# A change to a kernel

A Trainium2 kernel in Tile. Each change is traced through the code before it is run; then its result is given, and at the end why.

## The inputs

From the reference program:

~~~python
D_MODEL = 1024
BATCH = 1
SEQ = 1024
DEPTH = 1
SSM_D_INNER = D_MODEL
SSM_HEAD_DIM = 64
SSM_HEADS = SSM_D_INNER // SSM_HEAD_DIM
SSM_GROUPS = 4
SSM_D_STATE = 128
SSM_CONV = 4
SSM_CHUNK = 128
SSM_CONV_DIM = SSM_D_INNER + 2 * SSM_GROUPS * SSM_D_STATE
SB_HEAD_DIM = 128
SB_HEADS = 4
SB_QBLK = 128
NSA_HEAD_DIM = 64
NSA_Q_HEADS = 8
NSA_KV_HEADS = 2
CMP_STRIDE = 16
CMP_LEN = 2 * CMP_STRIDE
SEL_BLOCK = 64
N_SEL = 8
WINDOW = 512
NSA_QBLK = 32
D_FF = 11 * D_MODEL // 4
FFN_CONV = 3
NORM_EPS = 1e-6
NEG = -1e30
BIG = 1e30
IN_SPLIT_SIZES = (SSM_D_INNER, SSM_CONV_DIM, SSM_HEADS, 3 * SB_HEADS * SB_HEAD_DIM,
                  NSA_Q_HEADS * NSA_HEAD_DIM, 6 * NSA_KV_HEADS * NSA_HEAD_DIM, 3 * NSA_Q_HEADS, 3 * D_MODEL)
D_IN = sum(IN_SPLIT_SIZES)
kernel_name = "hybrid_ssd_stickbreak_nsa_block"
~~~

The reference program's inputs, by name, type and shape:

~~~text
x: float32 [1, 1024, 1024]
pre_mix_norm: float32 [1, 1024]
w_in: float32 [1, 1024, 9000]
ssm_conv_w: float32 [1, 4, 2048]
ssm_conv_b: float32 [1, 2048]
ssm_dt_bias: float32 [1, 16]
ssm_a_log: float32 [1, 16]
ssm_d: float32 [1, 16]
ssm_norm: float32 [1, 1024]
cmp_pos_k: float32 [1, 32, 64]
cmp_w1_k: float32 [1, 2048, 64]
cmp_w2_k: float32 [1, 64, 64]
cmp_pos_v: float32 [1, 32, 64]
cmp_w1_v: float32 [1, 2048, 64]
cmp_w2_v: float32 [1, 64, 64]
w_br_ssm: float32 [1, 1024, 1024]
w_br_sb: float32 [1, 512, 1024]
w_br_nsa: float32 [1, 512, 1024]
w_out: float32 [1, 1024, 1024]
post_mix_norm: float32 [1, 1024]
pre_ffn_norm: float32 [1, 1024]
ffn_w_up: float32 [1, 1024, 5632]
ffn_conv_w: float32 [1, 3, 5632]
ffn_conv_b: float32 [1, 5632]
ffn_w_down: float32 [1, 2816, 1024]
post_ffn_norm: float32 [1, 1024]
~~~

## The kernel

This version passes the check below. Parts that the changes do not touch are left out, as marked.

~~~python
import itertools
from contextlib import ExitStack, nullcontext
import numpy as np
import concourse.bass as bass
import concourse.tile as tile
from concourse import mybir
from concourse._compat import with_exitstack
F32 = mybir.dt.float32
R32 = mybir.dt.float32r
BF = mybir.dt.bfloat16
AF = mybir.ActivationFunctionType
OP = mybir.AluOpType
# ... lines 13 to 15 left out
T = 1024
# ... lines 17 to 75 left out
    def units(w, cols, width=128):
        w = w[:, cols]
        k = w.shape[0] // 128
        u = w.shape[1] // width
        return np.ascontiguousarray(
            w.reshape(k, 128, u, width).transpose(2, 1, 0, 3).reshape(u, 128, k * width))
    def per_channel(v):
        v = v.reshape(-1, v.shape[-1] // 128, 128) if v.ndim > 1 else v.reshape(1, -1, 128)
        return v.transpose(2, 1, 0).reshape(128, -1)
    g = {k: np.asarray(v) for k, v in a.items()}
    x = g.pop("x")[0]
    g = {k: v[0] for k, v in g.items()}
    w = g["w_in"]
    ar = np.arange
    XB, SB, NQ, NK, NG, MG, DT = 1024, 3088, 4624, 5136, 5904, 5928, 3072
    cols = [NK + ar(128), NK + 128 + ar(128)]
    for h in range(4):
        cols += [SB + 512 * s + 128 * h + ar(128) for s in range(3)]
    for q in range(4):
        cols += [XB + 256 * q + ar(256), XB + 1024 + 128 * q + ar(128), XB + 1536 + 128 * q + ar(128),
                 256 * q + ar(256)]
    cols += [MG + ar(3072)]
    wfm = units(w, np.concatenate(cols))
    tm = np.concatenate([NQ + ar(512), NK + 256 + ar(128), NK + 512 + ar(128), NK + 384 + ar(128),
                         NK + 640 + ar(128), DT + ar(16), NG + ar(24)])
    out = {}
    for i, (c0, c1) in enumerate(TM_CHUNKS):
        u = w[:, tm[c0:c1]].reshape(4, 2, 128, c1 - c0).transpose(0, 2, 1, 3)
        out[f"wtm{i}"] = np.ascontiguousarray(u.reshape(4, 128, 2 * (c1 - c0)))
    xorder = np.concatenate([np.r_[2 * q:2 * q + 2, 8 + q, 12 + q] for q in range(4)])
    ch = (xorder[:, None] * 128 + ar(128)).reshape(-1)
    forder = np.stack([ar(NFF), NFF + ar(NFF)], 1).reshape(-1)
    fch = (forder[:, None] * 128 + ar(128)).reshape(-1)
    pv = np.concatenate([
        per_channel(g["pre_mix_norm"]), per_channel(g["pre_ffn_norm"]), per_channel(g["ssm_norm"]),
        per_channel(np.repeat(g["ssm_d"], 64)), per_channel(g["ssm_conv_w"][:, ch]),
        per_channel(g["ssm_conv_b"][ch]), per_channel(g["ffn_conv_w"][:, fch]),
        per_channel(g["ffn_conv_b"][fch]), per_channel(g["post_mix_norm"]),
        per_channel(g["post_ffn_norm"])], axis=1)
    assert pv.shape == (128, PV_N)
    up = g["ffn_w_up"]
    dn = g["ffn_w_down"]
    dns = [units(dn[c * 128:(c + n) * 128], ar(DM)) for c, n in DOWN]
    dns7 = [np.ascontiguousarray(dn[c * 128:(c + 4) * 128].reshape(2, 2, 128, 2, 2, 2, 128)
                                 .transpose(3, 5, 2, 1, 4, 0, 6).reshape(2, 2, 128, 1024)) for c in DOWN7]
    out.update(
        xT=np.ascontiguousarray(x.T), wfm=wfm, pv=np.ascontiguousarray(pv),
        hv=np.ascontiguousarray(np.stack([g["ssm_dt_bias"], g["ssm_a_log"]])),
        pos=np.ascontiguousarray(np.tile(np.stack([g["cmp_pos_k"], g["cmp_pos_v"]]).transpose(2, 0, 1), (2, 1, 1))
                                 .reshape(128, 64)),
        w1=np.ascontiguousarray(np.stack([g["cmp_w1_k"], g["cmp_w1_v"]]).reshape(2, 16, 2, 64, 64)
                                .transpose(0, 2, 3, 1, 4).reshape(2, 128, 1024)),
        w2=np.ascontiguousarray(np.stack([g["cmp_w2_k"], g["cmp_w2_v"]])),
        wb_ssm=units(g["w_br_ssm"], ar(DM)), wb_sb=units(g["w_br_sb"], ar(DM)),
        wb_nsa=units(g["w_br_nsa"], ar(DM)), wo=units(g["w_out"], ar(DM)),
        wup=units(up, fch), **{f"wdn{i}": d for i, d in enumerate(dns)},
        **{f"wds{i}": d for i, d in enumerate(dns7)})
    return out
TM_CHUNKS = [(0, 256), (256, 512), (512, 768), (768, 1064)]
DOWN7 = [6, 10, 14, 18]
DOWN = [(0, 2), (2, 4)]
LAST = [(0, 512), (512, 768), (768, 1024)]
START_GATES = 1
N_GATES = 12
SB_GATES = (12, 14, 16, 18, 22, 24)
SB_LATE = 24
SB_BACK = 3
NSA_FILL = (2, 0)
NSA_SLOTS = 10
NSA_START = 13
NSA_LAG = 3
NSA_EARLY = 0
NSA_AHEAD = 3, 2
NSA_SWITCH = (10, 2)
MM_LAG = 3
SB_FILL = (2.2, 2.2, 2.2, 2)
SSD_AT = (0, 1, 8, 9)
SSD_AHEAD = 6
SSD_FROM = 1
SSD_FILL = 2, 2
# ... lines 156 to 162 stand in the diff
U1_BUFS = 2
SNAPS = 6
OSQ = 6
ORDER7 = (1, 2, 6, 7, 5, 4, 3)
N_FIRST = 4
SB_SLO = 1
SB_WLO = 0
O_POOL = (0, 2)
H_POOL = (0, 1, 3, 5)
T_POOL = (range(8), (0, 1, 2))
T_AT = 3
@with_exitstack
def trunk(ctx: ExitStack, tc: tile.TileContext, A: dict, outT: bass.AP, dbg=None):
    nc = tc.nc
    act = nc.scalar.activation
    V, P = nc.vector, nc.gpsimd
    in_order = [False]
    def pe(f):
        def g(*a, **k):
            i = f(*a, **k)
            return tc.keep_in_program_order(i) if in_order[0] else i
        return g
    mm, tr = pe(nc.tensor.matmul), pe(nc.tensor.transpose)
    def fl(ap):
        return ap.bitcast(F32)
    cp = ctx.enter_context(tc.tile_pool(name="const", reuse_waits="tile", bufs=1))
    dram = ctx.enter_context(tc.tile_pool(name="scratch", reuse_waits="tile", bufs=1, space=DRAM))
    wp = ctx.enter_context(tc.tile_pool(name="w", reuse_waits="tile", bufs=1))
    TABLE = "natural_log_exp_and_others"
    nc.scalar.preload_act_table_set(TABLE)
    mixers = ExitStack()
    tp = mixers.enter_context(tc.tile_pool(name="tables", side="right", reuse_waits="tile", bufs=1))
    tab = tp.tile([128, C_N], F32, name="tab")
    pv = cp.tile([128, PV_N], F32, name="pv")
    ones = cp.tile([128, 128], F32, name="ones")
    V.memset(ones, 1.0)
    eps = cp.tile([128, 1], F32, name="eps")
    V.memset(eps, EPS)
    ident = cp.tile([128, 128], F32, name="ident")
    tri_i = tab[:, C_TI:C_TI + 128]
    rtab = tp.tile([128, 256], R32, name="rtab")
    tri_s_r, neg_tri_r = [rtab[:, 128 * i:128 * (i + 1)] for i in range(2)]
    sb_mask = tab[:, C_SM:C_SM + 256]
    def rsqrt_mean(r, v, ps, n):
        act(r, ps, AF.Ln, scale=1.0 / n, bias=eps)
        V.tensor_scalar(v, ps, 1.0 / n, EPS, op0=OP.mult, op1=OP.add)
        act(r, r, AF.Exp, scale=-0.5)
        V.tensor_tensor(v, v, r, op=OP.mult)
        V.scalar_tensor_tensor(v, v, -0.5, r, op0=OP.mult, op1=OP.mult)
        return V.scalar_tensor_tensor(r, v, 1.5, r, op0=OP.add, op1=OP.mult)
    def sigmoid(dst, src):
        act(dst, src, AF.Exp, scale=-1.0)
        act(dst, dst, AF.Ln, bias=1.0)
        act(dst, dst, AF.Exp, scale=-1.0)
    def pvc(base, i, n=1):
        return pv[:, base + i:base + i + n]
    scr = {}
    def scratch(name, shape):
        scr[name] = dram.tile(shape, F32, name=name, tag=name)
        return scr[name]
    y_d = scratch("y_d", [16 * 128, T])
    yl_d = scratch("yl_d", [4 * 128, T])
    g_d = scratch("g_d", [24 * 128, T])
    x1_d = scratch("x1_d", [DM, T])
    if dbg is not None:
        dbg.update(scr)
    def load_w(src, n, tiles=None, raw=None):
        if raw is None:
            raw = wp.tile([128, n], F32, name="wraw", bufs=2)
        nc.sync.dma_start(raw, src)
        hi, lo = tiles or (wp.tile([128, n], R32, name="whi", bufs=2), wp.tile([128, n], R32, name="wlo", bufs=2))
        act(hi, raw, AF.Copy)
        w = n if tiles else 256
        for c in range(0, n, w):
            s = slice(c, c + w)
            (V if tiles else P).tensor_tensor(lo[:, s], raw[:, s], fl(hi[:, s]), op=OP.subtract)
        return hi, lo
    def fm_unit(pool, w, rhs, nk, halves=(0, 1)):
        hi, lo = w
        out = []
        for h in halves:
            ps = pool.tile([128, 512], F32, name="dense", tag="dense")
            for k in range(nk):
                s = slice(k * 128, (k + 1) * 128)
                for a, b in ((hi, 0), (hi, 1), (lo, 0)):
                    mm(ps, a[:, s], rhs(k, h)[b], start=k == 0 and a is hi and b == 0, stop=k == nk - 1 and a is lo)
            out.append(ps)
        return out
    def half_unit(pool, w, rhs, nk, h, out):
        ps = pool.tile([128, 512], F32, name="dense", tag="dense")
        out.append(ps)
        hi, lo = w
        for k in range(nk):
            s = slice(k * 128, (k + 1) * 128)
            for a, b in ((hi, 0), (hi, 1), (lo, 0)):
                mm(ps, a[:, s], rhs(k, h)[b], start=k == 0 and a is hi and b == 0, stop=k == nk - 1 and a is lo)
            yield
    def hs(h):
        return slice(h * 512, (h + 1) * 512)
    def conv(o, h, ps, taps, bias, halo):
        n = len(taps) - 1
        act(o, ps, AF.Identity, bias=bias, scale=taps[0])
        if h == 0:
            V.tensor_copy(halo[:, :n], ps[:, 512 - n:])
        for d in range(1, n + 1):
            V.scalar_tensor_tensor(o[:, d:], ps[:, :512 - d], taps[d], o[:, d:], op0=OP.mult, op1=OP.add)
            if h == 1:
                V.scalar_tensor_tensor(o[:, :d], halo[:, n - d:n], taps[d], o[:, :d], op0=OP.mult, op1=OP.add)
    st1 = ctx.enter_context(ExitStack())
    hx = ExitStack()
    hp = hx.enter_context(tc.tile_pool(name="hT", reuse_waits="tile", bufs=1))
    h_hi = hp.tile([128, 8, T], R32, name="h_hi")
    h_lo = hp.tile([128, 8, T], R32, name="h_lo")
    psd = st1.enter_context(tc.tile_pool(name="psd", reuse_waits="tile", bufs=2, space=PSUM))
    psa = st1.enter_context(tc.tile_pool(name="psa", reuse_waits="tile", bufs=1, space=PSUM))
    def h_rhs(k, h):
        s = slice(h * 512, (h + 1) * 512)
        return h_hi[:, k, s], h_lo[:, k, s]
    PS_BUFS = dict(s=2, t=2, o=1, b=1)
    def ps_(tag, dt=F32):
        return psa.tile([128, 512], dt, name="ps_" + tag, tag=tag, bufs=PS_BUFS[tag])
    def ps_s():
        return ps_("s")
    def ps_t():
        return ps_("t")
    def ps_o():
        return ps_("o")
    def ps_b(dt=F32):
        return ps_("b", dt)
    def ps_tb():
# ... lines 293 to 310 stand in the diff
    def load_tm(ci, pool):
        return [tm_part(ci, p, P, pool) for p in range(4)]
    def tm_products(ps, ci, ws, t, k):
        n = TM_CHUNKS[ci][1] - TM_CHUNKS[ci][0]
        hi, lo = ws[k // 2]
        s = slice((k % 2) * n, (k % 2 + 1) * n)
        ts = slice(t * 128, (t + 1) * 128)
# ... lines 318 to 324 stand in the diff
    nc.scalar.dma_start(pv, A["pv"])
    nc.scalar.dma_start(ident, A["c_tab"][:, 0:128])
    for h in range(2):
        for k in range(8):
            x = x_t(F32)
            nc.sync.dma_start(x, A["xT"][k * 128:(k + 1) * 128, hs(h)])
            xs[h].append(x)
            if h == 0 and k in (1, 3, 5):
                tm0.append(tm_part(0, k // 2 + 1, V, tmw))
    nc.sync.dma_start(tab, A["c_tab"][:, 128:])
    V.tensor_copy(rtab, tab[:, C_TS:C_TS + 256])
    factor = []
    def first_half(h, tiles):
        ss = n1p.tile([128, 512], F32, name="ss", bufs=2)
        for k in range(8):
            x, hi = xs[h][k], h_hi[:, k, hs(h)]
            act(hi, x, AF.Copy, scale=pre[:, k:k + 1])
            V.scalar_tensor_tensor(h_lo[:, k, hs(h)], x, pre[:, k:k + 1], fl(hi), op0=OP.mult, op1=OP.subtract)
            if k == 0:
                act(ss, x, AF.Square)
            else:
                sq = n1p.tile([128, 512], F32, name="sq", bufs=2)
# ... lines 347 to 352 stand in the diff
                for m, ps in enumerate(pss):
                    tm_products(ps, 0, tm0, 4 * h + n + m, k)
            yield pss
        yield ss
    def ps_d():
        return psd.tile([128, 512], F32, name="dense", tag="dense")
    def norm(h, ss):
        ps = ps_d()
        for n in range(4):
            mm(ps[:, n:n + 1], ss[:, n * 128:(n + 1) * 128], ones[:, 0:1], start=True, stop=True)
        rt, rq = [n1p.tile([128, 4], F32, name=f"r{n}", bufs=2) for n in "tq"]
        factor.append(rsqrt_mean(rt, ps[:, 4:8], ps[:, 0:4], DM))
        V.tensor_scalar(rq, rt, 0.125, None, op0=OP.mult)
        rb = n1p.tile([128, 4, 128], F32, name="rb")
        act(rb, rt[:, :, None].to_broadcast([128, 4, 128]), AF.Copy)
        r = ps_b()
        for n in range(4):
# ... lines 370 to 376 stand in the diff
        for k in range(8):
# ... lines 378 to 384 stand in the diff
        for n, ps in enumerate(itertools.chain(*pss)):
# ... lines 386 to 399 stand in the diff
        for h in range(2):
            ps, = fm_unit(psd, w, h_rhs, 8, halves=(h,))
            evict(h, ps)
            yield
    def fine_steps(u, evict):
        w = load_w(A["wfm"][u], 1024)
        for h in range(2):
            out = []
            yield from half_unit(psd, w, h_rhs, 8, h, out)
            evict(h, out[0])
    class Fill:
        def __init__(self, *gens):
            self.g = itertools.chain(*gens)
        def take(self, n):
            for _ in itertools.islice(self.g, n):
                pass
        def rest(self):
            for _ in self.g:
                pass
    turn = [0]
    def weights7(wx, src0, src1, n):
        raws = []
        for m, src in enumerate((src0, src1)):
            raw = (wx if turn[0] % 3 == 2 else wp).tile([128, 1024], F32, name="wraw", bufs=1 + (turn[0] % 3 < 2))[:, :2 * n]
            turn[0] += 1
            nc.sync.dma_start(raw, src)
            raws.append(raw)
        a11, a12, a21, a22 = [r[:, s] for r in raws for s in (slice(0, n), slice(n, 2 * n))]
        whi, wlo = [wp.tile([128, 1024], R32, name=f"w{x}", bufs=2)[:, :2 * n] for x in ("hi", "lo")]
        ahi, alo = [wx.tile([128, 512], R32, name=f"a{x}", bufs=1)[:, :n] for x in ("hi", "lo")]
        act(whi, raws[0], AF.Copy)
        P.tensor_tensor(wlo, raws[0], fl(whi), op=OP.subtract)
        f31, f24 = [wx.tile([128, 1024], F32, name=f"uf{x}", bufs=1)[:, :2 * n] for x in range(2)]
        (h31, l31), (h24, l24) = [[wx.tile([128, 1024], R32, name=f"u{x}")[:, :2 * n] for x in ("hi", "lo")]
                                  for _ in range(2)]
        u3, u1, u2, u4 = [x[:, s] for x in (f31, f24) for s in (slice(0, n), slice(n, 2 * n))]
        P.tensor_tensor(u1, a21, a22, op=OP.add)
        P.tensor_tensor(u2, u1, a11, op=OP.add)
        P.tensor_tensor(u4, u2, a12, op=OP.add)
        act(h24, f24, AF.Copy)
        P.tensor_tensor(l24, f24, fl(h24), op=OP.subtract)
        P.tensor_tensor(u3, a11, a21, op=OP.add)
        act(h31, f31, AF.Copy)
        P.tensor_tensor(l31, f31, fl(h31), op=OP.subtract)
        act(ahi, a22, AF.Copy)
        P.tensor_tensor(alo, a22, fl(ahi), op=OP.subtract)
        lo, up = slice(0, n), slice(n, 2 * n)
        return {1: (whi[:, lo], wlo[:, lo]), 2: (whi[:, up], wlo[:, up]), 3: (h24[:, up], l24[:, up]),
                4: (ahi, alo), 5: (h31[:, up], l31[:, up]), 6: (h24[:, lo], l24[:, lo]), 7: (h31[:, lo], l31[:, lo])}
    def product(ps, w, rhs, q, first):
        hi, lo = w[q]
        for k, b in enumerate(rhs[q]):
            s = slice(k * 128, (k + 1) * 128)
            for n, (x, y) in enumerate(((hi, b[0]), (hi, b[1]), (lo, b[0]))):
                mm(ps, x[:, s], y, start=first and k == 0 and n == 0, stop=k == len(rhs[q]) - 1 and n == 2,
                   skip_group_check=True)
    def combos(b11, b12, b21, b22, eng):
        eng.tensor_tensor(b22, b12, b22, op=OP.subtract)
        eng.tensor_tensor(b12, b11, b12, op=OP.subtract)
        eng.tensor_tensor(b11, b22, b11, op=OP.subtract)
        eng.tensor_tensor(b21, b11, b21, op=OP.add)
    gp = hx.enter_context(tc.tile_pool(name="gp", reuse_waits="tile", bufs=2))
    def gates(j0, j1, steps=unit_steps):
        for j in range(j0, j1):
            def evict(h, ps):
                e = gp.tile([128, 512], F32, name="gate_e")
                sigmoid(e, ps)
                nc.sync.dma_start(g_d[j * 128:(j + 1) * 128, hs(h)], e)
# ... lines 468 to 475 stand in the diff
            combos(*b, V)
            for q, n, h in ((1, 0, 0), (2, 4, 0), (3, 4, 1)):
                rhs[q][k] = h_rhs(k + n, h)
            for q, t in zip((6, 5, 4, 7), b):
                rhs[q][k] = t
        for q in (6, 7, 5, 4):
            for k in range(4):
                t, hi, lo = rhs[q][k], x_t(), x_t()
                act(hi, t, AF.Copy)
                V.tensor_tensor(lo, t, fl(hi), op=OP.subtract)
                rhs[q][k] = hi, lo
        Fill(gates(0, START_GATES)).rest()
        def snap(ps):
            t = x_t(F32)
            act(t, ps, AF.Copy)
            return t
        for q, m in itertools.product(range(4), (0, 2, 1)):
            u0 = 6 * q + 2 * m
            halos = [ev.tile([128, 4], F32, name="halo", bufs=4) for _ in range(2)]
            def evict(n, h, ps):
                o = ev.tile([128, 512], F32, name="o")
                if m < 2:
                    cu = q * 4 + 2 * m + n
                    conv(o, h, ps, [pvc(PV_CW, 4 * cu + 3 - d) for d in range(4)], pvc(PV_CB, cu), halos[n])
                act(o, o if m < 2 else ps, AF.Silu)
                nc.sync.dma_start(s_d[(u0 + n) * 128:(u0 + n + 1) * 128, hs(h)], o)
            w = weights7(wx, A["wfm"][U_SSM + u0], A["wfm"][U_SSM + u0 + 1], 512)
            x, y, z, v = ps_d(), ps_s(), ps_t(), (ps_o, ps_b)[m % 2]()
            product(x, w, rhs, 1, True)
            s1 = snap(x)
            product(y, w, rhs, 2, True)
            V.tensor_tensor(y, y, s1, op=OP.add)
            evict(0, 0, y)
            product(x, w, rhs, 6, False)
            s2 = snap(x)
            product(z, w, rhs, 7, True)
            product(x, w, rhs, 5, False)
            s3 = snap(x)
            product(v, w, rhs, 4, True)
            V.tensor_tensor(s2, z, s2, op=OP.subtract)
            V.tensor_tensor(v, v, s2, op=OP.add)
            evict(1, 0, v)
            V.tensor_tensor(z, z, s3, op=OP.subtract)
            evict(1, 1, z)
            product(x, w, rhs, 3, False)
            evict(0, 1, x)
    ssm_units()
    tc.keep_in_program_order(nc.scalar.preload_act_table_set(TABLE))
    early.close()
    both = ExitStack()
    keep = both.enter_context(tc.tile_pool(name="keep", side="right", reuse_waits="tile", bufs=1))
    dte = keep.tile([128, 2, 8, 16], F32, name="dte")
    dta = keep.tile([128, 8, 16], F32, name="dta")
    acu = keep.tile([128, 8, 16], F32, name="acu")
    eac = keep.tile([128, 8, 16], F32, name="eac")
    eend = keep.tile([128, 8, 16], F32, name="eend")
    ac_d = dram.tile([3, 8, 16, 128], BF, name="ac_d", tag="ac_d")
    sel = keep.tile([24, 8], BF, name="sel")
    V.tensor_tensor(sel, ident[0:24, 0:8], ident[0:24, 8:16], op=OP.add)
    V.tensor_tensor(sel, sel, ident[0:24, 16:24], op=OP.add)
    ident_b = keep.tile([128, 128], BF, name="ident_b")
    V.tensor_copy(ident_b, ident)
    mask_d = keep.tile([128, 128], BF, name="mask_d")
    V.tensor_copy(mask_d, tab[:, C_MD:C_MD + 128])
    nsa = ExitStack()
    nsa_stage(nc, tc, nsa, locals())
    nsa.close()
    hd = both.enter_context(tc.tile_pool(name="sb_ssd", side="right", reuse_waits="tile", bufs=2))
    def row_t(dt=F32):
        return hd.tile([128, 512], dt, name="row", bufs=26)
    def ssm_rows(q, ns, row=row_t, halves=(0, 1)):
        for h, n in itertools.product(halves, ns):
            r = ssm[q].setdefault(n, [])
            assert len(r) == h
            r.append(row())
            nc.sync.dma_start(r[h], s_d[(6 * q + n) * 128:(6 * q + n + 1) * 128, hs(h)])
    ssm = [{} for _ in range(4)]
    sb = ExitStack()
    sb_stage(nc, tc, sb, locals())
    sb.close()
    hx.close()
    st2 = ExitStack()
    lop = st2.enter_context(tc.tile_pool(name="lo", reuse_waits="tile", bufs=1))
    third = both.enter_context(tc.tile_pool(name="third", side="right", reuse_waits="tile", bufs=2))
    def third_t(dt=F32):
        return third.tile([128, 512], dt, name="third", bufs=16)
    def lo_t(dt=R32):
        return lop.tile([128, 512], dt, name="lo", bufs=16)
# ... lines 564 to 572 left out
def nsa_stage(nc, tc, es, env):
    E = L(env)
    A, act, V, P, mm, tr, fl = E.A, E.act, E.V, E.P, E.mm, E.tr, E.fl
    ident, ps_s, ps_t, ps_o, ps_b, ps_tb = E.ident, E.ps_s, E.ps_t, E.ps_o, E.ps_b, E.ps_tb
    kp = es.enter_context(tc.tile_pool(name="nsa_k", reuse_waits="tile", bufs=1))
    V_hi = kp.tile([128, 8, 2, 2, 65], R32, name="V_hi")
    V_lo = kp.tile([128, 8, 2, 2, 65], R32, name="V_lo")
# ... lines 580 to 595 left out
    tmw = start.enter_context(tc.tile_pool(name="tm_w2", side="right", reuse_waits="tile", bufs=1))
    early = ExitStack()
    wk = early.enter_context(tc.tile_pool(name="nsa_w", side="right", reuse_waits="tile", bufs=1))
    ks_ = ExitStack()
    kt = ks_.enter_context(tc.tile_pool(name="nsa_kt", side="right", reuse_waits="tile", bufs=1))
# ... lines 601 to 611 left out
    ck = ck_.enter_context(tc.tile_pool(name="cmp", reuse_waits="tile", bufs=1))
# ... lines 613 to 615 left out
    for s in range(2):
# ... lines 617 to 622 left out
        def evict(h, ps):
            for b, g, q in itertools.product(range(2), range(2), range(2)):
# ... lines 625 to 627 left out
        for _ in E.unit_steps(E.U_CMP + s, evict):
# ... lines 629 to 636 left out
        pt = ps_b()
# ... lines 638 to 642 left out
        pk = ps_b()
# ... lines 644 to 655 left out
    kg = es.enter_context(tc.tile_pool(name="nsa_kg", reuse_waits="tile", bufs=1))
    K1 = [kg.tile([128, T], R32, name=f"K1_{a}") for a in range(2)]
    K2 = [kg.tile([128, T], R32, name=f"K2_{a}") for a in range(2)]
    kx_ = ExitStack()
    kx = kx_.enter_context(tc.tile_pool(name="nsa_kx", reuse_waits="tile", bufs=1))
# ... lines 661 to 665 left out
    def keys(g):
        for a in range(2):
            k1, k2 = (K1[a], K2[a]) if g == 0 else (kx.tile([64, T], R32, name="k1"), kx.tile([128, T], R32, name="k2"))
            for c in range(2):
                p = ps_s()
# ... lines 671 to 685 left out
    E.token_major(2, E.load_tm(2, tmw), ev_keys)
# ... lines 687 to 690 left out
    E.token_major(3, E.load_tm(3, tmw), ev_values)
# ... lines 692 to 707 left out
    early.close()
    start.close()
    wk = es.enter_context(tc.tile_pool(name="nsa_q", reuse_waits="tile", bufs=2))
# ... lines 711 to 713 left out
    def compressed(g, i):
# ... lines 715 to 719 left out
        pq = ps_b()
# ... lines 721 to 725 left out
        ps = pq[:, 256:]
# ... lines 727 to 732 left out
        V.tensor_tensor(ps, ps, bias, op=OP.add)
# ... lines 734 to 762 left out
        pt = ps_b()
# ... lines 764 to 776 left out
        Q1 = wk.tile([128, 512], R32, name="Q1", bufs=4)
        Q2 = wk.tile([128, 512], R32, name="Q2", bufs=4)
        p1 = ps_b()
# ... lines 780 to 786 left out
        p2 = ps_b(BF)
# ... lines 788 to 791 left out
    def maxima(g, i):
# ... lines 793 to 796 left out
        for h in range(4):
            for a in range(2):
                lo, hi = k0s[a] * 128, (i + 1) * 128
                parts = [(lo, hi)] if hi - lo <= 512 else [(lo, lo + (hi - lo) // 256 * 128),
                                                          (lo + (hi - lo) // 256 * 128, hi)]
                for n, (c0, c1) in enumerate(parts):
                    pm = ps_t()
# ... lines 804 to 814 left out
        pz = ps_t()
        p3 = pz[:, :256].bitcast(BF)
        m = pz[:, 256:264].rearrange("p (h a) -> p h a", a=2)
        V.tensor_reduce(m, mx, axis=AX, op=OP.max)
# ... lines 819 to 827 left out
    def attend():
        run = []
        def score(g, i, a, kb):
            Q1, Q2, _ = res[g, i]
            pz = ps_s()
# ... lines 833 to 843 left out
            hi = wk.tile([128, 512], R32, name="wT_hi", bufs=W_BUFS[1])
            lo = wk.tile([128, 512], R32, name="wT_lo", bufs=W_BUFS[2])
# ... lines 846 to 849 left out
        def value(w, g, i, a, kb):
# ... lines 851 to 857 left out
            if kb == i:
                oT = wk.tile([128, 512], F32, name="oT", bufs=2)
                act(oT[:65], po[0][:65], AF.Copy)
                later.append((1, lambda: merge(oT, g, i, a)))
        def merge(oT, g, i, a):
            y = res[g, i][2]
            pb = ps_s()
# ... lines 865 to 867 left out
            f = wk.tile([128, 4], F32, name="of")
# ... lines 869 to 872 left out
            if a == 1:
                later.append((2, lambda: finish(g, i, y)))
        def finish(g, i, y):
            pt = ps_s()
# ... lines 877 to 884 left out
        while True:
# ... lines 886 to 888 left out
            wait.append(b and (score(*b), *b))
# ... lines 890 to 900 left out
    next(att)
    slot = [0]
    class Stream:
        def __init__(self, make, ok):
            self.make, self.ok, self.g, self.done, self.at = make, ok, None, 0, 0
        def step(self, n, m=0):
# ... lines 907 to 910 left out
            if next(self.g, 0) == 0:
# ... lines 912 to 919 left out
    for n in range(-2, 17):
# ... lines 921 to 925 left out
        slots = NSA_START if n < 0 else NSA_LAG + 6 if n == 16 else max(NSA_SLOTS - (n in (8, 9)), nb + (nb in (10, 11)))
        it = iter(blocks)
        blocks = [next(it) if (m + 1) * nb // slots > m * nb // slots else None for m in range(slots)]
# ... lines 929 to 931 left out
        for m, b in enumerate(blocks):
# ... lines 933 to 941 left out
            next(att)
# ... lines 943 to 950 left out
    ps = ps_b()
# ... lines 952 to 971 left out
def sb_stage(nc, tc, es, env):
    E = L(env)
    A, act, V, P, mm, tr, fl = E.A, E.act, E.V, E.P, E.mm, E.tr, E.fl
    ident, ps_s, ps_t, ps_o, ps_b = E.ident, E.ps_s, E.ps_t, E.ps_o, E.ps_b
    row_t = E.row_t
    wks = [es.enter_context(tc.tile_pool(name=f"sb_w{c}", reuse_waits="tile", bufs=2)) for c in range(2)]
    def project(h, res):
        res.extend([row_t(R32) for _ in range(2)] for _ in range(6))
# ... lines 980 to 996 left out
            pt = E.psd.tile([128, 512], F32, name="dense", tag="dense")
# ... lines 998 to 1002 left out
        for n, ev in enumerate((ev_q, ev_k, ev_v)):
            yield from E.fine_steps(E.U_SB + 3 * h + n, ev)
    def chain(h, c, ps_z, ps_out, q_hi, q_lo, k_hi, k_lo, v_hi, v_lo):
# ... lines 1006 to 1034 left out
        def carry(kb):
# ... lines 1036 to 1041 left out
            s_hi = tl("s_hi", R32)
            s_lo = tl("s_lo", R32)
# ... lines 1044 to 1047 left out
        def value(kb):
# ... lines 1049 to 1053 left out
            w_hi = tl("w_hi", R32)
            w_lo = tl("w_lo", R32)
# ... lines 1056 to 1060 left out
            last.append(i)
# ... lines 1062 to 1066 left out
        y_hi, y_lo = tl("w_hi", R32), tl("w_lo", R32)
        act(y_hi, po, AF.Copy)
        V.tensor_tensor(y_lo, po, fl(y_hi), op=OP.subtract)
# ... lines 1070 to 1072 left out
    def attend(h, fill, late, *qkv):
        gens = [chain(h, 1, ps_s, ps_o, *qkv), chain(h, 0, ps_t, ps_b, *qkv)]
        n = m = i = 0
        while gens:
            for x in list(gens):
                if len(gens) == 2 and x is gens[1] and n % 2:
                    continue
                if next(x, 0) == 0:
# ... lines 1081 to 1103 left out
def ssd_stage(nc, tc, es, env):
    E = L(env)
    A, act, V, P, mm, tr, fl = E.A, E.act, E.V, E.P, E.mm, E.tr, E.fl
    ident, ps_s, ps_t, ps_o, ps_b, pvc = E.ident, E.ps_s, E.ps_t, E.ps_o, E.ps_b, E.pvc
    y1p = es.enter_context(tc.tile_pool(name="ssd_y1", reuse_waits="tile", bufs=1))
    wk = es.enter_context(tc.tile_pool(name="ssd_w", reuse_waits="tile", bufs=2))
    yb = [es.enter_context(tc.tile_pool(name="ssd_y0", reuse_waits="tile", bufs=1)), y1p]
# ... lines 1111 to 1116 left out
    def scan(q, x0, x1, B, C):
        xs = x0, x1
        first_ce = ce_t()
        states = []
        hs = slice(4 * q, 4 * q + 4)
        ac = acs[q]
        def front(c):
# ... lines 1124 to 1131 left out
            act_marks.append(act(df, df, AF.Exp, scale=-1.0))
# ... lines 1133 to 1137 left out
            pt = ps_t()
            for n in range(2):
                tr(pt[:, n * 128:(n + 1) * 128], xs[n][h][:, cs], ident)
            tr(pt[:, 256:384], B[h][:, cs], ident)
            mm(pt[:, 384:512], B[h][:, cs], C[h][:, cs], start=True, stop=True)
            if c == 0:
                states.append(wk.tile([128, 4, 64], F32, name="state"))
# ... lines 1145 to 1148 left out
            V.tensor_tensor(xd, pt[:, None, :256].rearrange("p a (h d) -> p a h d", h=4).to_broadcast([128, 2, 4, 64]),
                            E.dte[:, :, c, hs, None].to_broadcast([128, 2, 4, 64]), op=OP.mult)
            dve_marks.append(V.tensor_tensor(dec, dec, Bc[:, 1:2, :].to_broadcast([128, 4, 128]), op=OP.mult))
            return c, h, cs, xd, dec, ce, Bc
        def back(c, h, cs, xd, W, ce, Bc):
            state = states[0]
            sf = state.rearrange("p h d -> p (h d)")
            bank = (ps_o if q % 2 else ps_b)()
# ... lines 1157 to 1162 left out
            if c < 7:
# ... lines 1164 to 1168 left out
                else:
                    P.tensor_tensor(state, state, E.eend[:, c, hs, None].to_broadcast([128, 4, 64]), op=OP.mult)
                    V.tensor_tensor(sf, sf, pst, op=OP.add)
            for n in range(2):
                x = xs[n][h][:, cs]
                V.scalar_tensor_tensor(x, x, pvc(PV_D, 2 * q + n), bank[:, n * 128:(n + 1) * 128],
                                       op0=OP.mult, op1=OP.add)
        def norm(h):
            zs = [held[q][n][h] for n in (4, 5)]
            for n, z in enumerate(zs):
                (V if h and q > 1 else P).tensor_tensor(xs[n][h], xs[n][h], z, op=OP.mult)
                act(z, xs[n][h], AF.Square)
            V.tensor_tensor(zs[0], zs[0], zs[1], op=OP.add)
            later.append([SSD_LATE[0], sums, h, zs])
        def sums(h, zs):
            ps = ps_t()
# ... lines 1185 to 1190 left out
            later.append([SSD_LATE[1], out, h, zs, ps])
        def out(h, zs, ps):
# ... lines 1193 to 1195 left out
            for n, z in enumerate(zs):
                V.scalar_tensor_tensor(z, xs[n][h], pvc(PV_SSM, 2 * q + n), ps, op0=OP.mult, op1=OP.mult)
                hi, lo = [(E.third_t if q % 2 else E.row_t)(R32) for _ in range(2)]
# ... lines 1199 to 1225 left out
    def fetch(k0, h):
        out = []
        for k in range(4):
            hi, lo = [yb[h].tile([128, 512], R32, name="y", bufs=8) for n in range(2)]
            loaded.append(nc.sync.dma_start(fl(lo), E.y_d[(k0 + k) * 128:(k0 + k + 1) * 128, E.hs(h)]))
            out.append((hi, lo))
        return out
    def split(ys):
        for hi, lo in ys:
# ... lines 1235 to 1237 left out
    def sb_rows(h):
        out = []
        for k in range(4):
            hi, lo = [yb[h].tile([128, 512], R32, name="y", bufs=8) for n in range(2)]
            for t, d, k0 in ((hi, E.y_d, 8), (lo, E.yl_d, 0)):
                loaded.append(nc.sync.dma_start(fl(t), d[(k0 + k) * 128:(k0 + k + 1) * 128, E.hs(h)]))
            out.append((hi, lo))
        return out
    class Bank:
        def tile(self, *a, **k):
            return ps_s()
    def two_units(br, j0):
        raw = E.wp.tile([128, 1024], F32, name="wraw", bufs=2)
        hi, lo = [E.wp.tile([128, 1024], R32, name=f"w{n}", bufs=2) for n in ("hi", "lo")]
        for m in range(2):
            nc.sync.dma_start(raw[:, E.hs(m)], A["wb_nsa" if br == 2 else "wb_sb"][j0 + m])
        act(hi, raw, AF.Copy)
        for c in range(0, 1024, 256):
            s = slice(c, c + 256)
            P.tensor_tensor(lo[:, s], raw[:, s], fl(hi[:, s]), op=OP.subtract)
        return hi, lo
    def branches(ys):
        pairs = [(br, j0) for br in (2, 1) for j0 in range(0, 8, 2)]
        parts = [(0, 0), (1, 0), (0, 1), (1, 1)] + [(n, h) for n in range(2, 8) for h in range(2)]
        order = [(pairs[n][0], pairs[n][1] + m, h) for n, h in parts for m in range(2)]
        order += [(0, j, 0) for j in range(4)]
        es = []
        def gate_rows():
            if order:
                br, j, h = order.pop(0)
                e = E.row_t()
                es.append((e, nc.sync.dma_start(e, E.g_d[(br * 8 + j) * 128:(br * 8 + j + 1) * 128, E.hs(h)])))
# ... lines 1270 to 1272 left out
        ws = {0: two_units(*pairs[0])}
        for n, h in parts:
            br, j0 = pairs[n]
            if n + 1 not in ws:
                ws[n + 1] = two_units(*pairs[n + 1]) if n < 7 else E.load_w(A["wb_ssm"][0], 1024)
            for m in range(2):
# ... lines 1279 to 1282 left out
                yield from E.half_unit(Bank(), [x[:, E.hs(m)] for x in ws[n]], lambda k, _: ys[br, h][k], 4, h, out)
# ... lines 1284 to 1291 left out
        def evict(j):
# ... lines 1293 to 1298 left out
        for j, k in enumerate((6, 4)):
            w = ws[8] if j == 0 else E.load_w(A["wb_ssm"][j], 1024)
            gens.append(E.half_unit(Bank(), w, lambda k, h: E.ys[k, h], 8, 0, outs[j]))
            yield from itertools.islice(gens[j], k)
        for j, g in enumerate(gens):
            yield from g
            evict(j)
        for j in range(2, 4):
# ... lines 1307 to 1309 left out
            evict(j)
    held = E.ssm
# ... lines 1312 to 1323 left out
    while n == 0 or any(gens):
# ... lines 1325 to 1328 left out
        for q, at in enumerate(SSD_AT):
# ... lines 1330 to 1333 left out
            if gens[q]:
                for m in range(1 + (n > at)):
                    with ExitStack() as behind:
# ... lines 1337 to 1339 left out
                        ended = next(gens[q], 0) == 0
# ... lines 1341 to 1353 left out
def tail_stage(nc, tc, es, env):
    E = L(env)
    A, act, V, P, mm, tr, fl, pvc = E.A, E.act, E.V, E.P, E.mm, E.tr, E.fl, E.pvc
    load_w, fm_unit = E.load_w, E.fm_unit
    mp = es.enter_context(tc.tile_pool(name="hi", reuse_waits="tile", bufs=1))
    def hi_t(dt=R32):
        return mp.tile([128, 512], dt, name="hi", bufs=16)
    lo_t = E.lo_t
    mix, h2 = {}, {}
    hs = E.hs
    br = ExitStack()
    bt = br.enter_context(tc.tile_pool(name="br", reuse_waits="tile", bufs=4))
    E.st1.close()
    psd = es.enter_context(tc.tile_pool(name="psd2", reuse_waits="tile", bufs=6, space=PSUM))
    psn = es.enter_context(tc.tile_pool(name="psn", reuse_waits="tile", bufs=2, space=PSUM))
    order = [(j, 0) for j in range(4)] + [(j, 1) for j in (2, 3, 0, 1)]
    order += [(j0 + m, h) for j0 in (4, 6) for h in range(2) for m in range(2)]
    for j, h in order:
        if h == 0 and j in E.begun:
            e = E.part[h, j]
        else:
            e = bt.tile([128, 512], F32, name="ge")
            nc.sync.dma_start(e, E.g_d[j * 128:(j + 1) * 128, hs(h)])
# ... lines 1377 to 1381 left out
        hi, lo = mix[h, j] = hi_t(), lo_t()
        act(hi, e, AF.Copy)
        V.tensor_tensor(lo, e, fl(hi), op=OP.subtract)
# ... lines 1385 to 1387 left out
    up_ = es.enter_context(tc.tile_pool(name="up", side="right", reuse_waits="tile", bufs=U_BUFS))
    op2 = es.enter_context(tc.tile_pool(name="o", reuse_waits="tile", bufs=1))
    def x_t(dt=R32):
        return op2.tile([128, 512], dt, name="x", bufs=26)
    op = ExitStack()
    ow = op.enter_context(tc.tile_pool(name="ow", reuse_waits="tile", bufs=2))
    rows, w_o = [], {}
    for h in range(2):
        o = [x_t(F32) for _ in range(8)]
        rows.append(o)
# ... lines 1398 to 1429 left out
        if h == 1:
            sums.append(psn.tile([128, 512], F32, name="psn", tag="psn"))
        for j in range(8):
            x = ow.tile([128, 512], F32, name="ox", bufs=8)
            nc.sync.dma_start(x, A["xT"][j * 128:(j + 1) * 128, hs(h)])
# ... lines 1435 to 1439 left out
            else:
                sq = ow.tile([128, 512], F32, name="osq", bufs=OSQ)
                act(sq, o[j], AF.Square)
                sqs.append(sq)
                sum_up(sqs, j)
            nc.sync.dma_start(E.x1_d[j * 128:(j + 1) * 128, hs(h)], o[j])
# ... lines 1446 to 1460 left out
    wx = wx_.enter_context(tc.tile_pool(name="wx", reuse_waits="tile", bufs=2))
    fw = es.enter_context(tc.tile_pool(name="ffn", side="right", reuse_waits="tile", bufs=1))
    def bank():
        return psd.tile([128, 512], F32, name="dense", tag="dense")
# ... lines 1465 to 1486 left out
    def gated(f, h, st):
        m = st[0, h]
        gate_marks.append(V.tensor_tensor(m, st["gelu", h], st[1, h], op=OP.mult))
        if not in_pairs(f):
            nc.sync.dma_start(m_d[f * 128:(f + 1) * 128, hs(h)], m)
# ... lines 1492 to 1500 left out
        if f % 2 and h:
            later.extend(combine(p, even[0], even[1], st[0, 0], m))
# ... lines 1503 to 1527 left out
    def early7(src0, src1):
        a11, a12, a21, a22 = [up_.tile([128, 512], F32, name="snap", bufs=SNAPS) for _ in range(4)]
        for t, src, h in ((a21, src1, 0), (a22, src1, 1), (a11, src0, 0), (a12, src0, 1)):
            nc.sync.dma_start(t, src[:, hs(h)])
        ahi, alo = [wx.tile([128, 512], R32, name=f"a{x}", bufs=1) for x in ("hi", "lo")]
        f31, f24 = [wx.tile([128, 1024], F32, name=f"uf{x}", bufs=1) for x in range(2)]
        (h31, l31), (h24, l24) = [[wx.tile([128, 1024], R32, name=f"u{x}") for x in ("hi", "lo")] for _ in range(2)]
        u3, u1, u2, u4 = [x[:, hs(h)] for x in (f31, f24) for h in range(2)]
        P.tensor_tensor(u1, a21, a22, op=OP.add)
        P.tensor_tensor(u2, u1, a11, op=OP.add)
        P.tensor_tensor(u4, u2, a12, op=OP.add)
        act(h24, f24, AF.Copy)
        P.tensor_tensor(l24, f24, fl(h24), op=OP.subtract)
        P.tensor_tensor(u3, a11, a21, op=OP.add)
        act(h31, f31, AF.Copy)
        P.tensor_tensor(l31, f31, fl(h31), op=OP.subtract)
        act(ahi, a22, AF.Copy)
        P.tensor_tensor(alo, a22, fl(ahi), op=OP.subtract)
        def rest():
            whi, wlo = [E.wp.tile([128, 1024], R32, name=f"w{x}", bufs=2) for x in ("hi", "lo")]
            for h, a in enumerate((a11, a12)):
                act(whi[:, hs(h)], a, AF.Copy)
                P.tensor_tensor(wlo[:, hs(h)], a, fl(whi[:, hs(h)]), op=OP.subtract)
            return {1: (whi[:, hs(0)], wlo[:, hs(0)]), 2: (whi[:, hs(1)], wlo[:, hs(1)]),
                    3: (h24[:, hs(1)], l24[:, hs(1)]), 4: (ahi, alo), 5: (h31[:, hs(1)], l31[:, hs(1)]),
                    6: (h24[:, hs(0)], l24[:, hs(0)]), 7: (h31[:, hs(0)], l31[:, hs(0)])}
        return rest
    def up_pair(f, rhs, between=None, w=None):
        st = {}
        w = w or E.weights7(wx, A["wup"][2 * f], A["wup"][2 * f + 1], 512)
# ... lines 1558 to 1562 left out
        V.tensor_tensor(y, y, s1, op=OP.add)
# ... lines 1564 to 1570 left out
        V.tensor_tensor(s2, z, s2, op=OP.subtract)
# ... lines 1572 to 1574 left out
        V.tensor_tensor(v, v, s2, op=OP.add)
        conv(2 * f + 1, 0, v, st)
        V.tensor_tensor(z, z, s3, op=OP.subtract)
# ... lines 1578 to 1592 left out
    parts = []
    for k in range(4):
# ... lines 1595 to 1605 left out
        parts += [(5, k, t1, hi_t), (4, k, t4, lo_t)]
    for q, k, t, place in sorted(parts, key=lambda x: (-x[0], x[1])):
# ... lines 1608 to 1612 left out
        hi, lo = hi_t(), lo_t()
        return split_to(hi, lo, src)
    def split_to(hi, lo, src, by_psum=False):
# ... lines 1616 to 1621 left out
        V.tensor_tensor(lo, whole, fl(hi), op=OP.subtract)
        return hi, lo
    def m_split(f, h):
        return split_in(m_d[f * 128:(f + 1) * 128, hs(h)])
# ... lines 1626 to 1635 left out
    def weights(c, d):
        return E.weights7(wx, A[f"wds{c}"][d, 0], A[f"wds{c}"][d, 1], 512)
# ... lines 1638 to 1661 left out
    def down_first(f0, nf, ms):
        n = nf * 128
        for j in range(8):
            raw = E.wp.tile([128, 1024], F32, name="wraw", bufs=2)[:, :n]
            nc.sync.dma_start(raw, A["wdn0"][j])
            hi, lo = [up_.tile([128, n], R32, name=f"f{x}", bufs=2) for x in ("hi", "lo")]
            act(hi, raw, AF.Copy)
            P.tensor_tensor(lo, raw, fl(hi), op=OP.subtract)
            pss = fm_unit(psd, (hi, lo), lambda k, h: ms[f0 + k, h], nf)
            for h, ps in enumerate(pss):
                a = x_t(F32)
                acc[h].append(a)
# ... lines 1674 to 1694 left out
    ws = []
    def w_split(j, place):
        ws.append(load_w(A[f"wdn{last}"][j], 512, place, up_.tile([128, 512], F32, name="snap", bufs=SNAPS)))
# ... lines 1698 to 1706 left out
    x1p = es.enter_context(tc.tile_pool(name="x1", reuse_waits="tile", bufs=1))
    x1s = [x1p.tile([128, 8, 512], F32, name=f"x1_{h}") for h in range(2)]
    with tc.issue_after(late.ins):
        for h in range(2):
            nc.sync.dma_start(x1s[h], E.x1_d[:, hs(h)].rearrange("(a p) t -> p a t", p=128))
# ... lines 1712 to 1714 left out
        ps, r = [psn.tile([128, 512], F32, name="psn", tag="psn") for _ in range(2)]
# ... lines 1716 to 1725 left out
        ps = ps[:, :W]
        v = up_.tile([128, 512], F32, name="u1", bufs=U1_BUFS)[:, :W]
        act(v, ps, AF.Identity, scale=1.0 / DM, bias=E.eps)
        act(ps, ps, AF.Ln, scale=1.0 / DM, bias=E.eps)
        act(ps, ps, AF.Exp, scale=-0.5)
        V.tensor_tensor(v, v, ps, op=OP.mult)
        V.scalar_tensor_tensor(v, v, -0.5, ps, op0=OP.mult, op1=OP.mult)
        V.scalar_tensor_tensor(ps, v, 1.5, ps, op0=OP.add, op1=OP.mult)
# ... lines 1734 to 1743 left out
    for s0, s1 in LAST:
# ... lines 1745 to 1755 left out
        for j in range(8):
            ps = bank()
            hi, lo = ws[j]
# ... lines 1759 to 1766 left out
            if wide or j > 0:
                sq = up_.tile([128, 512], F32, name="snap", bufs=SNAPS)
                act(sq[:, :W], a, AF.Square)
                if wide:
                    sqs.append(sq)
# ... lines 1772 to 1782 left out
def kernel(**inputs):
# ... lines 1784 to 1788 left out
    A = {k: nc.dram_tensor("in_" + k, v.shape, mybir.dt.from_np(v.dtype), kind="ExternalInput").ap()
# ... lines 1790 to 1795 left out
~~~

## The check

Each version is built for the chip and then run in the instruction-level simulator with its race detector on. The run must end, and the outputs must be finite and agree with the reference within bounds. A version can fail by a data race, a semaphore race, a deadlock, NaN or inf, wrong values, a read of memory that it has not written, or a refusal by the build. The simulator fills memory that was never written with NaN and refuses most reads of bytes that still belong to an earlier tile. Tile gives a tile its slot at its first write; tiles of one tag take their slots in the order in which the code first writes them, while other ready work may be reordered; a deadlock over slots is found when the kernel is built.

## Change 1, to the kernel above

~~~diff
--- before.py
+++ after.py
@@ -156,7 +156,10 @@
 SSD_LATE = 1, 0
 SSD_ROWS = {3: [(2, range(4), (0,))], 5: [(3, range(4), (0,))], 7: [(2, range(4), (1,)), (3, range(4), (1,))],
             11: [(2, (4, 5), (0,)), (3, (4, 5), (0,))], 14: [(2, (4, 5), (1,)), (3, (4, 5), (1,))]}
-X_BUFS = 36
+X_FIRST = 16
+X_LAST = 20
+TM_FIRST = 6
+H_LO_POOL = (), (3, 7)
 W_BUFS = (3, 4, 4)
 U_BUFS = 4
 U0_BUFS = 6
@@ -293,18 +296,23 @@
         return ps_("t", BF)
     early = ExitStack()
     xp = early.enter_context(tc.tile_pool(name="xt", side="right", reuse_waits="tile", bufs=1))
+    wx0 = early.enter_context(tc.tile_pool(name="wx0", side="right", reuse_waits="tile", bufs=2))
+    ev = early.enter_context(tc.tile_pool(name="ev", side="right", reuse_waits="tile", bufs=2))
+    x_pools, x_turn = [(xp, X_FIRST)], itertools.count()
     def x_t(dt=R32):
-        return xp.tile([128, 512], dt, name="x", bufs=X_BUFS)
+        pool, n = x_pools[next(x_turn) % (X_FIRST + X_LAST) >= X_FIRST]
+        return pool.tile([128, 512], dt, name="x", bufs=n)
     start = ExitStack()
     tmw = start.enter_context(tc.tile_pool(name="tm_w", side="right", reuse_waits="tile", bufs=1))
     n1 = ExitStack()
     n1p = n1.enter_context(tc.tile_pool(name="n1", side="right", reuse_waits="tile", bufs=1))
     def tm_part(ci, p, eng, tmw, queue=nc.sync):
         n = 2 * (TM_CHUNKS[ci][1] - TM_CHUNKS[ci][0])
-        raw = tmw.tile([128, 592], F32, name="traw", bufs=2)[:, :n]
+        w, bufs = (512, TM_FIRST) if ci < 2 else (592, 4)
+        raw = tmw.tile([128, w], F32, name="traw", bufs=2)[:, :n]
         queue.dma_start(raw, A[f"wtm{ci}"][p])
-        hi = tmw.tile([128, 592], R32, name="thi", bufs=4)[:, :n]
-        lo = tmw.tile([128, 592], R32, name="tlo", bufs=4)[:, :n]
+        hi = tmw.tile([128, w], R32, name="thi", bufs=bufs)[:, :n]
+        lo = tmw.tile([128, w], R32, name="tlo", bufs=bufs)[:, :n]
         act(hi, raw, AF.Copy)
         eng.tensor_tensor(lo, raw, fl(hi), op=OP.subtract)
         return hi, lo
@@ -318,7 +326,7 @@
         for m, (a, b) in enumerate(((h_hi, hi), (h_hi, lo), (h_lo, hi))):
             mm(ps[:, :n], a[:, k, ts], b[:, s], start=k == 0 and m == 0, stop=k == 7 and m == 2)
     q_d = scratch("q_d", [2, 8, 128, 256])
-    xs, tm0 = [[], []], []
+    xs, tm0, tm1 = [[], []], [], []
     pre = cp.tile([128, 8], F32, name="pre")
     nc.scalar.dma_start(pre, A["pv"][:, PV_PRE:PV_PRE + 8])
     tm0.append(tm_part(0, 0, V, tmw, nc.scalar))
@@ -347,6 +355,8 @@
                 act(sq, x, AF.Square)
                 with tc.issue_after(factor[0].ins) if h == 1 and k >= 3 else nullcontext():
                     V.tensor_tensor(ss, ss, sq, op=OP.add)
+        if h == 1:
+            tm1.extend(load_tm(1, tmw))
         for n in range(0, 4, len(tiles[0])):
             pss = [f() for f in tiles[n // len(tiles[0])]]
             for k in range(8):
@@ -370,7 +380,7 @@
             tr(r[:, n * 128:(n + 1) * 128], rb[:, n, :], ident)
         return rq, r
     def q_out(ci, t, ps, scale):
-        q = tmw.tile([128, 256], F32, name="q_out", bufs=2)
+        q = tmw.tile([128, 256], F32, name="q_out", bufs=4)
         act(q, ps[:, :256], AF.Copy, scale=scale)
         nc.scalar.dma_start(q_d[ci, t], q)
     def normalise(h, r):
@@ -378,7 +388,7 @@
             x = xs[h][k]
             V.scalar_tensor_tensor(x, x, pvc(PV_PRE, k), r, op0=OP.mult, op1=OP.mult)
             act(h_hi[:, k, hs(h)], x, AF.Copy)
-            (P if k % 2 else V).tensor_tensor(h_lo[:, k, hs(h)], x, fl(h_hi[:, k, hs(h)]), op=OP.subtract)
+            (P if k in H_LO_POOL[h] else V).tensor_tensor(h_lo[:, k, hs(h)], x, fl(h_hi[:, k, hs(h)]), op=OP.subtract)
     for h, tiles in ((0, [[ps_s, ps_s, ps_t, ps_t]]), (1, [[ps_o, ps_d], [ps_s, ps_s]])):
         *pss, ss = first_half(h, tiles)
         rq, r = norm(h, ss)
@@ -386,14 +396,15 @@
             q_out(0, 4 * h + n, ps, rq[:, n:n + 1])
         normalise(h, r)
     n1.close()
-    def token_major(ci, ws, evict):
+    def token_major(ci, ws, evict, banks=(ps_t, ps_s) * 4):
         for t in range(8):
-            ps = (ps_t, ps_s)[t % 2]()
+            ps = banks[t]()
             for k in range(8):
                 tm_products(ps, ci, ws, t, k)
             evict(t, ps)
-    token_major(1, load_tm(1, tmw), lambda t, ps: q_out(1, t, ps, 0.125))
+    token_major(1, tm1, lambda t, ps: q_out(1, t, ps, 0.125), (ps_t, ps_t, ps_b, ps_t, ps_s, ps_t, ps_s, ps_t))
     start.close()
+    x_pools.append((early.enter_context(tc.tile_pool(name="xu", side="right", reuse_waits="tile", bufs=1)), X_LAST))
     U_CMP, U_SB, U_SSM, U_GATE = 0, 2, 14, 38
     def unit_steps(u, evict):
         w = load_w(A["wfm"][u], 1024)
@@ -468,8 +479,7 @@
             yield from steps(U_GATE + j, evict)
     s_d = scratch("s_d", [24 * 128, T])
     def ssm_units():
-        wx = early.enter_context(tc.tile_pool(name="wx0", side="right", reuse_waits="tile", bufs=2))
-        ev = early.enter_context(tc.tile_pool(name="ev", side="right", reuse_waits="tile", bufs=2))
+        wx = wx0
         rhs = {q: [None] * 4 for q in range(1, 8)}
         for k in range(4):
             b = [xs[h][k + n] for n in (0, 4) for h in range(2)]
~~~

### Trace

1. The diff, hunk by hunk.
 - Constants: `X_BUFS = 36` becomes `X_FIRST = 16`, `X_LAST = 20`; `TM_FIRST = 6` and `H_LO_POOL` are new.
 - Pools: `wx0` and `ev` open directly after `xt` on the right side. `x_t` picks pool and `bufs` from a running counter.
 - `tm_part`: width 512 with 6 slots for chunks 0 and 1, otherwise 592 with 4.
 - `tm1` list: filled inside `first_half(1)` before its products.
 - `q_out`: 2 slots become 4.
 - `normalise`: the engine for `h_lo` is chosen by `H_LO_POOL[h]`.
 - `token_major`: takes a `banks` tuple; chunk 1 uses `tm1` and eight named banks.
 - After `start.close()`, pool `xu` is appended to `x_pools`.
 - `ssm_units`: `wx = wx0`; `ev` comes from the enclosing scope.

2. Names. `x_pools[...]` is indexed by a boolean. Index 1 exists only after `start.close()`. Calls before that point: `xs` is filled by two halves of 8, counter values 0 to 15, and 15 >= 16 is false. Every early call takes index 0. The next call is in `ssm_units`, after the append. `ev` and `wx0` are bound before `ssm_units` runs. No index error.

3. Space at the start, right side above the tables. `xt`: 16 × 2 KiB = 32. `wx0`: `wraw` 4, `ahi`/`alo` 4, `uf0`/`uf1` 8, `uhi`/`ulo` two slots each 16, together 32. `ev`: `o` 4 and small halos. `tm_w`: `traw` 4, `thi` 12, `tlo` 12, `q_out` 4, together 32. `n1`: `ss` 4, `sq` 4, `rb` 2 and small tiles. The sum is about 110 KiB. In the old SSM phase, 72 + 32 + 4 = 108 KiB stood beside `gp` with 4 KiB more, and `gp` is not open at the start. The new SSM phase is 32 + 36 + 40 = 108. The peak does not grow, so space closes.

4. Do 6 `thi` slots suffice for eight parts? `tm0` holds 4, and `tm1` parts 0 and 1 take the other two. Parts 2 and 3 wait for `tm0[0]` and `tm0[1]`. The last readers of `tm0[0]` are the products `tm_products(ps, 0, tm0, 4 * h + n + m, k)` of the second group of h = 1, which need banks and `h_hi`, not `tm1`. The raw tiles have two slots, and parts 2 and 3 reuse them after the first splits. The splits of parts 2 and 3 can stand behind those products, since other ready work may be reordered around them. Nothing in `tm0`'s products depends on a `tm1` tile, so no cycle is found here.

5. Widths and operands. Chunk 1 has n = 2 × 256 = 512, which fits width 512. Chunk 3 has 2 × 296 = 592, which fits 592. GpSimd in `normalise` reads `x` and `h_hi`, both SBUF, and writes SBUF; the Trainium skill's PSUM page bars GpSimd only from PSUM. With `H_LO_POOL[0]` empty, half 0 goes to VectorE throughout. All legal.

6. Banks for chunk 1: t, t, b, t, s, t, s, t is eight entries for t = 0 to 7. The `ps_b` bank was last `r` in `norm(1, ...)`, read by `normalise(1, r)`, which does not wait on chunk 1. Slot reuse orders the two. The default tuple `(ps_t, ps_s) * 4` equals the old alternation. Closed.

7. `x_t` in `ssm_units`, split phase. The loop `for q in (6, 7, 5, 4)` with `for k in range(4)` calls `x_t()` twice per trip, 32 calls, counter values 16 to 47. Values 16 to 35 go to `xu`: all 8 tiles of q = 6, all 8 of q = 7, and `hi`, `lo` of q = 5 for k = 0 and 1. That fills its 20 slots. Values 36 to 47 give 0 to 11 modulo 36 and go to `xt`.

8. Can `xt` serve those 12? `xs` holds all 16 slots at first. The zip gives q = 6 `xs[0][k]`, q = 5 `xs[1][k]`, q = 4 `xs[0][k+4]`, q = 7 `xs[1][k+4]`. When q = 5, k = 2 is reached, the sources of q = 6, of q = 7 and two of q = 5 are released: 10 free. The last trip, q = 4, k = 3, brings the total taken to 12 with 15 sources released. This phase ends with 4 slots of `xt` free and `xu` full.

9. Snaps. `snap` calls `x_t(F32)` three times per `(q, m)` trip, 12 trips, 36 calls, counter values 48 to 83. Trip 0 takes 48, 49, 50, modulo 36 12, 13, 14: `xt`. Trip 1: `s1` is 51, modulo 15: `xt`. Then `s2` is 52, and 52 mod 36 = 16, so 16 >= 16 is true and the tile is asked of `xu` with tag `x` and 20 slots.

10. Is any `xu` slot free at that snap? Its occupants are `rhs[6]`, `rhs[7]` and `rhs[5][0..1]`. Readers are `product(x, w, rhs, 6, False)`, `product(z, w, rhs, 7, True)` and `product(x, w, rhs, 5, False)`, once in each of the 12 trips, through `for k, b in enumerate(rhs[q])`. The last readers stand in trip 11, so no occupant is released before that trip.

11. Does the dependence close into a cycle? `s2 = snap(x)` of trip 1 must write an `xu` slot. The next product into bank `x` in that trip, `product(x, w, rhs, 5, False)`, overwrites what the snap reads and so follows it. The later trips' `x = ps_d()` tiles share the two `psd` banks, and trip 1's tile cannot be released until its snap is done. Trip 2's tile is held too, since its snaps, values 54 to 56, are also sent to the full `xu`. So trip 3 cannot start `x`, and trip 11, whose products would release the `xu` slots, never comes. The snap waits for trip 11, and trip 11 waits for the snap.

12. Could the old version have met the same? It had one tag of 36 slots, with 32 held by `rhs` and 4 left for snaps in any rotation. The split leaves the 4 spare slots in `xt` but sends counter values 52 to 71 to `xu`, which has none spare. All lines calling this `x_t` are printed: 16, 32 and the snaps, so the count stands.

13. Weighing. Space, widths, banks and `tm1` slots close. The `xu` wait does not depend on the schedule: twenty permanent tiles occupy twenty slots while a twenty-first is required before their last reads. Slot deadlocks are found while the kernel is built, ahead of any simulated value. The forecast is a deadlock at the second snap of the second SSM trip.

Verdict before the run: it deadlocks (chance of passing: 4 in 100).

### Result

The version deadlocked.

~~~text
DeadlockException: Deadlock detected!
Tile x_1202 (needed by I-1203, InstActivation from kernel.py::500) is waiting for a slot of tag 'x' (without tag= or offset=, a tile's tag is its name) of pool 'xu' (bufs=20); all of that tag's slots are held by x_833, x_834, x_837, x_838, x_841, x_842, x_845, x_846, x_849, x_850, x_853, x_854, x_857, x_858, x_861, x_862, x_865, x_866, x_869, x_870.
Tile uhi_1282 (needed by I-1287, InstActivation from kernel.py::450) is waiting for a slot of tag 'uhi' (without tag= or offset=, a tile's tag is its name) of pool 'wx0' (bufs=2); all of that tag's slots are held by uhi_1142, uhi_1144.
Tile wraw_1594 (needed by I-1595, InstDMACopy from kernel.py::436) is waiting for a slot of tag 'wraw' (without tag= or offset=, a tile's tag is its name) of pool 'w' (bufs=2); all of that tag's slots are held by wraw_1430, wraw_1432.
Tile uf0_1440 (needed by I-1446, InstTensorTensor from kernel.py::447) is waiting for a slot of tag 'uf0' (without tag= or offset=, a tile's tag is its name) of pool 'wx0' (bufs=1); all of that tag's slots are held by uf0_1278.
Tile wraw_1732 (needed by I-1733, InstDMACopy from kernel.py::436) is waiting for a slot of tag 'wraw' (without tag= or offset=, a tile's tag is its name) of pool 'wx0' (bufs=1); all of that tag's slots are held by wraw_1592.
Tile dense_1456 (needed by I-1460, InstMatmult from kernel.py::185) is waiting for a slot of tag 'dense' (without tag= or offset=, a tile's tag is its name) of pool 'psd' (bufs=2); all of that tag's slots are held by dense_1156, dense_1294.
Tile ps_o_1459 (needed by I-1535, InstMatmult from kernel.py::185) is waiting for a slot of tag 'o' of pool 'psa' (bufs=1); all of that tag's slots are held by ps_o_1159.
Tile ps_s_1619 (needed by I-1636, InstMatmult from kernel.py::185) is waiting for a slot of tag 's' of pool 'psa' (bufs=2); all of that tag's slots are held by ps_s_1295, ps_s_1457.
[cut]
~~~

## Trying a fix

Steps 9 to 11 found it: x_1202, written by I-1203, is trip 1's `s2`; x_833 to x_870 are the 20 `rhs` tiles filling `xu`. The modulo in `x_t` is the fault. Snaps must stay in `xt`, which has four spare slots. The message is cut.

~~~diff
--- before.py
+++ after.py
@@ -301,5 +301,5 @@
     x_pools, x_turn = [(xp, X_FIRST)], itertools.count()
     def x_t(dt=R32):
-        pool, n = x_pools[next(x_turn) % (X_FIRST + X_LAST) >= X_FIRST]
+        pool, n = x_pools[X_FIRST <= next(x_turn) < X_FIRST + X_LAST]
         return pool.tile([128, 512], dt, name="x", bufs=n)
     start = ExitStack()
~~~

Counter values 16 to 35 fill `xu` once; 0 to 15 and everything from 36 on use `xt`. There 12 permanent tiles leave four slots for the three snaps of each trip, the same margin as in the old pool of 36. Pool sizes do not change. The remaining risk is a fault hidden behind this one, such as a race where `xu` reuses the bytes of `tm_w`; Tile should order that reuse, so passing is likely. Chance of passing: 92 in 100.

The patched version passed the check.

The build completes and the check passes, so the run confirms the cure; the patched version was not run on a chip. It gives up nothing of the split: `xu` still serves the first 20 split tiles. "Snaps must stay in `xt`" is too strong: three more slots in `xu`, if space allowed and if still only 20 split tiles went there, would also give each trip's snaps room there. Raising `X_LAST` to 23 alone would not do it, because it also moves the counter's bound and 23 split tiles would fill the 23 slots. That size was not tried, and no hunk was tested alone.

## Why change 1 failed

The deciding rule is that a tile waits at its first write for a slot of its own tag in its own pool. "The check" gives the first write, and the message names the tag and the pool. A free slot of the same size and name in another pool does not help.

Before the change one pool of 36 slots protected these lines: the 32 split tiles could sit in any of them, and the snaps rotated through whichever four were left.

On a chip. The build stops while the instructions are being ordered, so no program exists and nothing reaches a chip.

The trace in hindsight. The real cause was reached. Steps 7 to 11 decide it: the pool of each counter value, the long-lived occupants, value 52 as the first snap sent to `xu`, and the two `psd` slots that close the cycle. The patched version leaves every other line of the change as it was and passes, which bears this out.

Step 11 uses a wrong word. `product(x, w, rhs, 5, False)` does not overwrite the bank: with `first` False every `start` is False, so it adds to what `s2` reads. It still changes those bytes, so it has to follow the snap and the cycle stands.

Step 4 argued that the later `tm1` splits can stand behind the `tm0` products. The patched version keeps all four `tm1` loads in `first_half(1)` and builds, so that wait closes no cycle.

To carry over. When one tag is split into two pools chosen by a call counter, list which pool each call gets past the first wrap, and check that no tile, short-lived or not, is sent to a pool whose slots are all held by tiles with last reads that can only come after its first write.
